# A change to a kernel

A Trainium2 kernel in Tile. Each change is traced through the code before it is run; then its result is given, and at the end why.

## The inputs

From the reference program:

~~~python
D_MODEL = 1024
BATCH = 1
SEQ = 512
DEPTH = 2
MEM_LEN = 256
HEAD_DIM = 64
DIFF_HEADS = 4
DIFF_QK = 32
DIFF_V = 2 * DIFF_QK
MLA_HEADS = 4
MLA_Q_RANK = 256
MLA_KV_RANK = 128
MLA_NOPE = 64
MLA_ROPE = 32
MLA_V = 64
SWA_Q_HEADS = 8
SWA_KV_HEADS = 2
SWA_GROUP = SWA_Q_HEADS // SWA_KV_HEADS
SWA_WINDOW = 128
D_MIX = DIFF_HEADS * DIFF_V + MLA_HEADS * MLA_V + SWA_Q_HEADS * HEAD_DIM
IN_SIZES = [DIFF_HEADS * 2 * DIFF_QK, DIFF_HEADS * 2 * DIFF_QK, DIFF_HEADS * DIFF_V,
            MLA_Q_RANK, MLA_KV_RANK, MLA_ROPE,
            SWA_Q_HEADS * HEAD_DIM, SWA_KV_HEADS * HEAD_DIM, SWA_KV_HEADS * HEAD_DIM]
D_IN = sum(IN_SIZES)
IN_SPLITS = [int(v) for v in np.cumsum(IN_SIZES)[:-1]]
X_HEADS = 4
X_HEAD_DIM = D_MODEL // X_HEADS
D_FF = -(-8 * D_MODEL // (3 * 256)) * 256
N_ALIBI = DIFF_HEADS + SWA_Q_HEADS
QBLK = 128
ROPE_THETA = 10000.0
EPS = 1e-6
N_MEM = 256
MIX_HALF = D_MODEL // 2
A_HEADS = 4
A_HEAD_DIM = MIX_HALF // A_HEADS
PAD_MULTIPLE = 2048
def setup_inputs(seed=0):
    out = dict(first_inputs(seed))
    for name, value in second_inputs(seed + 1).items():
        if name != "x":
            out[name + "_2"] = value
    return out
def setup_inputs(seed=0):
    import zlib
    import numpy as np
    out = dict(_drawn_inputs(seed))
    spreads = {}
    factors = {'diff_head_g': 2.928,
     'mla_q_norm_g': 8.0,
     'mla_kv_norm_g': 8.0,
     'g_x_pre': 3.226,
     'g_x_post': 2.923,
     'g_ffn_pre': 2.871,
     'g_ffn_post': 3.966,
     'mem_norm_g_2': 8.0,
     'mix_norm_g_2': 4.55,
     'xattn_norm_g_2': 8.0,
     'mlp_norm_g_2': 4.621,
     'ev_q_norm_g_2': 8.0,
     'ev_k_norm_g_2': 8.0,
     'ev_conv_b_2': 3.495,
     'ev_gate_a_b_2': 8.0,
     'ev_gate_x_b_2': 8.0,
     'od_scale_2': 4.84,
     'xa_q_norm_g_2': 8.0,
     'xa_k_norm_g_2': 8.0}
    for name, (base, spread) in spreads.items():
        noise = np.random.default_rng([zlib.crc32(name.encode()), seed]).standard_normal(out[name].shape)
        drawn = base * np.exp(spread * noise) if base else spread * noise
        out[name] = __import__('jax').numpy.asarray(drawn.astype(out[name].dtype))
    for name, factor in factors.items():
        out[name] = (out[name] * factor).astype(out[name].dtype)
    return out
~~~

## The kernel

This version passes the check below. Parts that the changes do not touch are left out, as marked.

~~~python
import math
from contextlib import ExitStack
import numpy as np
import concourse.bass as bass
import concourse.tile as tile
from concourse import mybir
from concourse._compat import with_exitstack
F32 = mybir.dt.float32
F32R = mybir.dt.float32r
I32 = mybir.dt.int32
AF = mybir.ActivationFunctionType
ALU = mybir.AluOpType
AX = mybir.AxisListType
P = 128
S = 512
NT = S // P
D = 1024
KD = D // P
MEM = 256
# ... lines 20 to 37 left out
for _ in range(4):
# ... lines 39 to 43 left out
    cols = {}
# ... lines 45 to 48 left out
    sl = np.zeros((P, 6))
# ... lines 50 to 79 left out
def two_blocks(ctx: ExitStack, tc: tile.TileContext, I, out):
# ... lines 81 to 95 stand in the diff
        cnt[0] += 1
# ... lines 97 to 114 stand in the diff
    nsm = _SMALL.shape[1]
# ... lines 116 to 120 left out
    ident = cs("ident")
# ... lines 122 to 127 left out
    def load_x(src, after=None):
# ... lines 129 to 133 left out
    def load_bcast(row, after=None):
        t = r4([P, D], F32, "gb")
        hold(t, after)
# ... lines 137 to 143 stand in the diff
        v = sm(n, "var")
        if add is None:
            nc.gpsimd.tensor_scalar(v, ssq, inv, EPS, op0=ALU.mult, op1=ALU.add)
        else:
            nc.vector.scalar_tensor_tensor(
                out=v, in0=ssq, scalar=inv, in1=add, op0=ALU.mult, op1=ALU.add)
        r = sm(n, "rstd")
        nc.gpsimd.tensor_tensor(out=r, in0=v, in1=nhalf[:, :n], op=ALU.pow)
        return r
# ... lines 153 to 171 stand in the diff
            (eng or nc.vector).tensor_tensor(out=l, in0=src, in1=h.bitcast(F32), op=ALU.subtract)
        else:
            nc.scalar.activation(h, src, AF.Copy, scale=gain)
            nc.vector.scalar_tensor_tensor(
                out=l, in0=src, scalar=gain, in1=h.bitcast(F32), op0=ALU.mult, op1=ALU.subtract)
    def sq_halves(src, h, ssq):
        for hf in range(2):
# ... lines 179 to 188 left out
    def norm_halves(src, gb, out_half, tag, ssq=None, h=None):
        if h is None:
            h = [r2([P, S], F32, "h") for _ in range(2)]
        if ssq is None:
            ssq = sm(2, "ssq")
            sq_halves(src, h, ssq)
        r = rstd2(ssq, 1.0 / D)
        for j in range(2):
            a, b = j * 512, j * 512 + 512
            nc.vector.scalar_tensor_tensor(
                out=h[j], in0=src[:, a:b], scalar=r, in1=gb[:, a:b], op0=ALU.mult, op1=ALU.mult)
            pt = ps(tag, "tr")
# ... lines 201 to 211 stand in the diff
            prenorm_tile(x[t], gb, act, t, tag)
        return act
    def load_chunk(pieces, nk=2, ncols=512):
        raw = rawp.tile([P, nk, ncols], F32, tag="raw", name=nm("raw"))
        for (p0, p1), (c0, c1), ap in pieces:
            nc.sync.dma_start(out=raw[p0:p1, :, c0:c1], in_=ap)
        H = wp.tile([P, nk, ncols], F32R, tag="w", name=nm("wH"))
        L = wp.tile([P, nk, ncols], F32R, tag="w", name=nm("wL"))
# ... lines 220 to 222 left out
    def cols_of(w, ranges, row0=0, nk=2):
        n = sum(b - a for a, b in ranges)
        def src(kc):
            pieces, c = [], 0
            for a, b in ranges:
                r0 = row0 + kc * nk * P
                ap = w[r0:r0 + nk * P, a:b].rearrange("(k p) n -> p k n", p=P)
                pieces.append(((0, P), (c, c + b - a), ap))
                c += b - a
            return load_chunk(pieces, nk, n)
        src.nk = nk
        return src, n
    def three(o, wh, wl, ah, al, first, last, a_mode):
        if a_mode:
            mm(o, wh, ah, first, False)
            mm(o, wh, al, False, False)
            mm(o, wl, ah, False, last)
        else:
# ... lines 241 to 247 stand in the diff
        nk = getattr(src, "nk", 2)
        nkc = act.nk // nk
        banks = banks_of(tag, len(groups), "pA")
        ch = {}
        for a, b in ([(0, T // 2), (T // 2, T)] if halves else [(0, T)]):
            for kc in range(nkc):
                if kc not in ch:
                    ch[kc] = src(kc)
                H, L = ch[kc]
                for g, (c0, c1) in enumerate(groups):
                    for k2 in range(nk):
                        k = kc * nk + k2
                        three(banks[g][:, a:b], H[:, k2, c0:c1], L[:, k2, c0:c1],
# ... lines 261 to 267 stand in the diff
        nk = getattr(src, "nk", 2)
        nkc = act.nk // nk
        korder = korder or list(range(nkc))
        banks = banks_of(tag, nt, "pB")
        ch = {}
        def go(t, i):
            if i not in ch:
                ch[i] = src(korder[i])
            H, L = ch[i]
            for k2 in range(nk):
                k = korder[i] * nk + k2
                three(banks[t][:, :b - a], H[:, k2, a:b], L[:, k2, a:b],
                      act.h(k, t * P, (t + 1) * P), act.l(k, t * P, (t + 1) * P),
                      i == 0 and k2 == 0, i == nkc - 1 and k2 == nk - 1, False)
        if t_outer:
            for t in range(nt):
                for i in range(nkc):
                    go(t, i)
                evac(t, banks[t])
        else:
            for i in range(nkc):
                for t in range(nt):
                    go(t, i)
            for t in range(nt):
                evac(t, banks[t])
    def slab_AB(srcn, act, a_groups, evac_a, b_cols, evac_b):
# ... lines 294 to 304 stand in the diff
        q = [sm(2, "ssq2") for _ in range(NT)]
# ... lines 306 to 312 stand in the diff
                    nc.scalar.activation(junk, yt, AF.Square, accum_out=q[t][:, hf:hf + 1])
                    eng = nc.gpsimd if hf == 0 else nc.vector
                    eng.tensor_tensor(out=yt, in0=yt, in1=gb[:, a:b], op=ALU.mult)
                else:
                    nc.scalar.activation(junk, bank, AF.Square, accum_out=q[t][:, hf:hf + 1])
                    nc.vector.tensor_tensor(out=yt, in0=bank, in1=gb[:, a:b], op=ALU.mult)
                if hf == 1:
                    r = rstd2(q[t], 1.0 / D)
                    ssq = sm(2, "ssqx")
                    h = [r2([P, S], F32, "h") for _ in range(2)] if nxt is not None else None
# ... lines 323 to 337 stand in the diff
            a, b = hf * 512, hf * 512 + 512
            def f(t, bank):
                xs = x[t][:, a:b]
                nc.vector.tensor_tensor(out=xs, in0=bank, in1=xs, op=ALU.add)
                if nxt is not None:
                    junk = r2([P, S], F32, "sqj")
                    nc.scalar.activation(junk, xs, AF.Square, accum_out=q[t][:, hf:hf + 1])
# ... lines 345 to 353 stand in the diff
    def distances():
        pos = I["positions"]
        pp = sm(NT, "pos_p", I32)
# ... lines 357 to 381 left out
        pp = sm(NT, "pos_p", I32)
# ... lines 383 to 412 left out
    def mem_norm(memrow, grow, after=None):
        gb = load_bcast(grow, after)
        act = Act(8, MEM, "mem")
        for t in range(MEM // P):
# ... lines 417 to 433 stand in the diff
            slab_A(cols_of(wkv, [(h * 256, h * 256 + 256)], nk=4), act, ev, tag)
# ... lines 435 to 451 stand in the diff
                        nc.tensor.transpose(pt[:, i * 256 + t * P:i * 256 + (t + 1) * P],
                                            kn[t][:, gg * P:(gg + 1) * P], ident)
# ... lines 454 to 457 left out
    def head_norm(bank, dst, nh, hd):
        ssq = sm(nh, "hssq")
# ... lines 460 to 462 left out
        r = rstd_of(ssq, nh, 1.0 / hd)
        for h in range(nh):
            nc.vector.tensor_scalar(dst[:, h * hd:(h + 1) * hd], bank[:, h * hd:(h + 1) * hd],
# ... lines 466 to 494 stand in the diff
        cos, sin = tabs
# ... lines 496 to 506 left out
        nc.vector.tensor_reduce(out=lsum, in_=lpr.rearrange("p (a b) -> p a b", a=2),
# ... lines 508 to 521 stand in the diff
        nc.vector.tensor_scalar(hg, hg, 1.0 - lam_init, None, op0=ALU.mult)
# ... lines 523 to 528 left out
        def ev_cq(g, bank):
            H, L = r2([P, S], F32R, "cqH"), r2([P, S], F32R, "cqL")
            put_hl(H, L, bank, gain=qsc[:, 2 + g:3 + g])
            for r in range(2):
                h = 2 * g + r
                move(sq[h // 4][0:64, h % 4, :], H[64 * r:64 * r + 64, :])
                move(sq[h // 4][64:128, h % 4, :], L[64 * r:64 * r + 64, :])
# ... lines 536 to 542 stand in the diff
            r = rstd_of(ssq, 1, 1.0 / n)
            nc.vector.tensor_scalar(lat, bank[:, c0:c0 + n], r, None, op0=ALU.mult)
            tp = ps(tag, "ltr")
            for k in range(n // P):
                nc.tensor.transpose(tp[:, k * P:(k + 1) * P], lat[:, k * P:(k + 1) * P], ident)
            for k in range(n // P):
                h, l = dst(k)
                put_hl(h[:, t * P:(t + 1) * P], l[:, t * P:(t + 1) * P], tp[:, k * P:(k + 1) * P],
                       gain=gains[:, k:k + 1])
# ... lines 552 to 577 left out
        vt = [r4([P, 2, 384], F32, "vt") for _ in range(2)]
        ckH, ckL = r2([P, S], F32R, "ckvH"), r2([P, S], F32R, "ckvL")
# ... lines 580 to 586 stand in the diff
            return vt[kt // 2][:, kt % 2, 256 + g * 64:256 + (g + 1) * 64]
        stacks = []
        def slab_diff(j):
            dq, dk = a8([P, 4, S], F32R, "dq"), a8([P, 4, S], F32R, "dk")
            def ev(g, bank):
                H, L = r2([P, S], F32R, "dH"), r2([P, S], F32R, "dL")
# ... lines 593 to 600 left out
        mix = Act(8, S, "mix")
        ndt = distances()
        slope8 = cs("swaslope")
        def swa_tile(t):
            k0, k1 = max(0, (t - 1) * P), min(S, (t + 2) * P)
            n = k1 - k0
            nkt = n // P
            m0 = k0 - (t - 1) * P
# ... lines 609 to 626 stand in the diff
                nc.vector.tensor_tensor(out=nmm, in0=nmx, in1=nsink[:, 4 * g:4 * g + 4], op=ALU.min)
                dd = sm(4, "dd")
                nc.gpsimd.tensor_tensor(out=dd, in0=nmm, in1=sink[:, 4 * g:4 * g + 4], op=ALU.add)
                es = sm(4, "es")
# ... lines 631 to 656 stand in the diff
        swa_tile(0)
        swa_tile(1)
        slab_diff(1)
# ... lines 660 to 675 stand in the diff
                        nc.vector.tensor_tensor_reduce(
                            out=pm[m], in0=sc, in1=ndt[t], scale=-DIFF_SLOPES[h], scalar=BIG,
# ... lines 678 to 682 left out
                    nc.vector.scalar_tensor_tensor(out=cc, in0=cc, scalar=ss[:, 0:1], in1=nlam,
                                                   op0=ALU.mult, op1=ALU.mult)
# ... lines 685 to 703 stand in the diff
            nc.scalar.activation(sqr, tb, AF.Square)
            ssq = sm(8, "dssq")
            nc.vector.tensor_reduce(out=ssq, in_=sqr.rearrange("p (a b) -> p a b", b=64),
# ... lines 707 to 710 left out
            rr = rstd_of(ssq, 8, 1.0 / 64, add=e0)
            on = r2([P, S], F32, "don")
# ... lines 713 to 719 stand in the diff
        diff_pair(0)
# ... lines 721 to 727 left out
        for t in range(NT):
            ts_ = slice(t * P, (t + 1) * P)
            qp = ps("mm", "mqp")
# ... lines 731 to 737 left out
            kp = ps("mm", "mkp")
# ... lines 739 to 741 left out
            nc.scalar.copy(ks[:, :, 0:64], kp3[:, :, 0:64])
            nc.gpsimd.tensor_copy(ks[:, :, 64:96],
# ... lines 744 to 750 stand in the diff
                put_hl(dst[0][:96, :, ts_], dst[1][:96, :, ts_], t3[:96], gain=scl)
# ... lines 752 to 789 stand in the diff
        wo = I["w_out"][l]
        def src_out(a):
            def src(kc):
# ... lines 793 to 797 left out
                return load_chunk([
                    ((64 * g, 64 * g + 64), (0, 512),
# ... lines 800 to 806 stand in the diff
        qT = {}
        for hf in range(2):
            qt = [r4([P, 2, S], F32, "xq") for _ in range(2)]
            def ev(g, bank, hf=hf, qt=qt):
# ... lines 811 to 814 left out
        act3, nx = next_norm(I["g_ffn_pre"][l])
# ... lines 816 to 820 left out
        accs = None
        res = None
        for ci, (s0, s1) in enumerate(chunks):
            f = Act(2 * (s1 - s0), S, "f")
            for s in range(s0, s1):
                def ev(g, bank, s=s, st={}):
# ... lines 827 to 832 left out
                    nc.scalar.activation(sg, st[j], AF.Silu)
# ... lines 834 to 840 stand in the diff
                if first:
# ... lines 842 to 853 stand in the diff
                    nx(t, ssq, h)
                    if spill is not None:
# ... lines 856 to 858 left out
    def even_layer(act):
        w = I["ev_w_in_2"][0]
# ... lines 861 to 873 stand in the diff
                    scalar=BIG, op0=ALU.add, op1=ALU.min, accum_out=nmx)
                ss = sm(1, "ess")
                nc.scalar.activation(p[:, :n], p[:, :n], AF.Exp, scale=-1.0, bias=nmx, accum_out=ss)
# ... lines 877 to 883 stand in the diff
                if t % 2 == 0:
# ... lines 885 to 900 stand in the diff
        nl, al = sm(4, "nl"), sm(4, "al")
# ... lines 902 to 912 left out
        nc.vector.tensor_tensor(out=lu, in0=lu, in1=z, op=ALU.add)
# ... lines 914 to 923 stand in the diff
        xc = [xcp[:, g, :] for g in range(4)]
        def ev_xr(g, bank):
            xp = r4([P, S + 4], F32, "xp")
# ... lines 927 to 930 left out
            for j in range(1, 4):
                nc.vector.scalar_tensor_tensor(
                    out=xc[g], in0=xp[:, 1 + j:1 + j + S], scalar=cw[:, 4 * j + g:4 * j + g + 1],
                    in1=xc[g], op0=ALU.mult, op1=ALU.add)
# ... lines 935 to 941 stand in the diff
            nc.scalar.activation(ti[:, g, :], px, AF.Tanh, scale=0.5, bias=hxb[:, g:g + 1])
# ... lines 943 to 961 left out
        def ev_gate(g, bank):
# ... lines 963 to 971 left out
            put_hl(mix.h(4 + g), mix.l(4 + g), gx, eng=nc.gpsimd)
        slab_A(cols_of(w, [(2048, 2560)]), act, ev_gate)
# ... lines 974 to 985 stand in the diff
        v = a8([P, 4, S], F32, "ev")
        def ev_v(t, bank):
            nc.scalar.copy(v[:, t, :], bank)
        slab_B(cols_of(w, [(1024, 1536)]), act, ev_v)
        logc = a8([P, 4, S], F32, "logc")
        nc.sync.dma_start(out=logc, in_=I["c_logc"].rearrange("(k p) n -> p k n", p=P))
# ... lines 992 to 998 stand in the diff
        return act2, kv
    def odd_layer():
        gb = load_bcast(I["mix_norm_g_2"][1])
# ... lines 1002 to 1004 left out
        for t in range(NT):
            def put(j, p3, t=t):
                if j == 0:
# ... lines 1008 to 1014 stand in the diff
# ... lines 1015 to 1018 left out
        for g, wnd in enumerate(POOL_WINDOWS):
# ... lines 1020 to 1036 left out
            dT.append(e)
# ... lines 1038 to 1044 stand in the diff
                        mm(o[:, gg * 256:(gg + 1) * 256], dT[g][:, k, t * P:(t + 1) * P],
# ... lines 1046 to 1052 left out
    def second_rest(l, act2, kv, last):
        kT, v = kv
        oT = Act(8, S, "yo")
# ... lines 1056 to 1068 stand in the diff
                qT[(2 * hf + g // 2, g % 2)] = qt[g // 2][:, g % 2, :]
            cross_heads([2 * hf, 2 * hf + 1], lambda h, kk: qT[(h, kk)], kT, v, oT)
        act3, nx = next_norm(I["mlp_norm_g_2"][l])
        wo = I["xa_w_o_2"][l]
        out_residual([cols_of(wo, [(0, 512)]), cols_of(wo, [(512, 1024)])], oT, None, nx)
        w1, w2 = I["mlp_w1_2"][l], I["mlp_w2_2"][l]
        for c in range(4):
            f = Act(8, S, "m")
            for s in range(2):
                def ev(g, bank, s=s):
                    k = 4 * s + g
                    rl = r2([P, S], F32, "rl")
                    nc.scalar.activation(rl, bank, AF.Relu)
# ... lines 1082 to 1088 stand in the diff
                out_residual(srcs, f)
            else:
                out_residual(srcs, f, None, last)
# ... lines 1092 to 1098 left out
    act2, kv = even_layer(act)
    second_rest(0, act2, kv, None)
    act2, kv = odd_layer()
# ... lines 1102 to 1129 left out
~~~

## The check

Each version is built for the chip and then run in the instruction-level simulator with its race detector on. The run must end, and the outputs must be finite and agree with the reference within bounds. A version can fail by a data race, a semaphore race, a deadlock, NaN or inf, wrong values, a read of memory that it has not written, or a refusal by the build. The simulator fills memory that was never written with NaN and refuses most reads of bytes that still belong to an earlier tile. Tile gives a tile its slot at its first write; tiles of one tag take their slots in the order in which the code first writes them, while other ready work may be reordered; a deadlock over slots is found when the kernel is built.

## Change 1, to the kernel above

~~~diff
--- before.py
+++ after.py
@@ -81,15 +81,19 @@
     nc = tc.nc
     ctx.enter_context(nc.allow_non_contiguous_dma(reason="column slices"))
     const = ctx.enter_context(tc.tile_pool(name="const", bufs=1))
-    a8p = ctx.enter_context(tc.tile_pool(name="a8", bufs=10))
-    ring = ctx.enter_context(tc.tile_pool(name="ring", bufs=11))
-    r2p = ctx.enter_context(tc.tile_pool(name="r2", bufs=11))
+    a8p = ctx.enter_context(tc.tile_pool(name="a8", bufs=8))
+    ring = ctx.enter_context(tc.tile_pool(name="ring", bufs=10))
+    r2p = ctx.enter_context(tc.tile_pool(name="r2", bufs=6))
+    pp_ = ctx.enter_context(tc.tile_pool(name="pp", bufs=8))
+    ptp = ctx.enter_context(tc.tile_pool(name="ptp", bufs=2))
     wp = ctx.enter_context(tc.tile_pool(name="wp", bufs=10))
     rawp = ctx.enter_context(tc.tile_pool(name="raw", bufs=3))
-    smp = ctx.enter_context(tc.tile_pool(name="sm", bufs=40))
+    smp = ctx.enter_context(tc.tile_pool(name="sm", bufs=24))
+    slp = ctx.enter_context(tc.tile_pool(name="sl", bufs=14))
     rop = ctx.enter_context(tc.tile_pool(name="ro", bufs=3))
-    mmp = ctx.enter_context(tc.tile_pool(name="mmp", bufs=2, space=bass.MemoryType.PSUM))
-    atp = ctx.enter_context(tc.tile_pool(name="atp", bufs=6, space=bass.MemoryType.PSUM))
+    PS = bass.MemoryType.PSUM
+    psp = {n: ctx.enter_context(tc.tile_pool(name="ps" + n, bufs=b, space=PS))
+           for n, b in (("mm", 2), ("sc", 3), ("tp", 2), ("ob", 1))}
     drp = ctx.enter_context(tc.tile_pool(name="drp", bufs=1, space=bass.MemoryType.DRAM))
     cnt = [0]
     def nm(s):
@@ -97,18 +101,25 @@
         return f"{s}_{cnt[0]}"
     def r4(shape, dtype=F32, s="r4"):
         return ring.tile(shape, dtype, tag="r4", name=nm(s))
+    def pt8(shape, dtype=F32, s="pt"):
+        return ptp.tile(shape, dtype, tag="pt", name=nm(s))
+    def p2(shape, dtype=F32, s="p"):
+        return pp_.tile(shape, dtype, tag="p", name=nm(s))
     def a8(shape, dtype=F32, s="a8"):
         return a8p.tile(shape, dtype, tag="a8", name=nm(s))
     def r2(shape, dtype=F32, s="r2"):
         return r2p.tile(shape, dtype, tag="r2", name=nm(s))
     def sm(n, s="sm", dtype=F32):
         return smp.tile([P, n], dtype, tag="sm", name=nm(s))
+    def sl(n, s="sl", dtype=F32):
+        return slp.tile([P, n], dtype, tag="sl", name=nm(s))
     def ro(n, s="ro"):
         return rop.tile([P, n], F32, tag="ro", name=nm(s))
     def ps(tag, s="ps"):
-        return (mmp if tag == "mm" else atp).tile([P, 512], F32, tag=tag, name=nm(s))
+        return psp[tag].tile([P, 512], F32, tag=tag, name=nm(s))
     def banks_of(kind, n, s):
-        tags = ["mm", "mm", "att", "att"] if kind == "mix" else [kind] * 4
+        tags = {"A": ["mm", "mm", "tp", "tp"], "B": ["sc", "sc", "sc", "ob"],
+                "mm": ["mm", "mm"]}[kind]
         return [ps(tags[i], s) for i in range(n)]
     def mm(o, a, b, start, stop_):
         nc.tensor.matmul(o, a, b, start=start, stop=stop_)
@@ -137,7 +148,7 @@
         nc.sync.dma_start(out=t, in_=row.partition_broadcast(P))
         return t
     def load_col(row, n, s="gcol"):
-        t = sm(n, s)
+        t = sl(n, s)
         nc.sync.dma_start(out=t, in_=row.rearrange("(k p) -> p k", p=P))
         return t
     def rstd_of(ssq, n, inv, add=None):
@@ -153,19 +164,21 @@
     class Act:
         def __init__(self, nk=8, ntok=S, s="act"):
             self.nk, self.ntok = nk, ntok
+            self.per = 4 if ntok == S else 8
+            new = a8 if ntok == S else pt8
             self.H, self.L = [], []
-            for a in range(0, nk, 4):
-                n = min(4, nk - a)
-                if ntok == S:
-                    self.H.append(a8([P, n, ntok], F32R, s + "H"))
-                    self.L.append(a8([P, n, ntok], F32R, s + "L"))
-                else:
-                    self.H.append(r4([P, n, ntok], F32R, s + "H"))
-                    self.L.append(r4([P, n, ntok], F32R, s + "L"))
+            for a in range(0, nk, self.per):
+                n = min(self.per, nk - a)
+                self.H.append(new([P, n, ntok], F32R, s + "H"))
+                self.L.append(new([P, n, ntok], F32R, s + "L"))
+        def part(self, ts, j):
+            if self.per == 4:
+                return ts[j]
+            return ts[0][:, 4 * j:4 * j + 4]
         def h(self, k, a=0, b=None):
-            return self.H[k // 4][:, k % 4, a:self.ntok if b is None else b]
+            return self.H[k // self.per][:, k % self.per, a:self.ntok if b is None else b]
         def l(self, k, a=0, b=None):
-            return self.L[k // 4][:, k % 4, a:self.ntok if b is None else b]
+            return self.L[k // self.per][:, k % self.per, a:self.ntok if b is None else b]
     def put_hl(h, l, src, gain=None, eng=None):
         if gain is None:
             nc.scalar.copy(h, src)
@@ -201,11 +214,12 @@
             for i in range(4):
                 nc.tensor.transpose(pt[:, i * P:(i + 1) * P], h[j][:, i * P:(i + 1) * P], ident)
             out_half(j, pt.rearrange("p (k n) -> p k n", k=4))
-    def prenorm_tile(src, gb, act, t, tag="att", ssq=None, h=None):
+    def prenorm_tile(src, gb, act, t, tag="tp", ssq=None, h=None):
         def put(j, p3):
-            put_hl(act.H[j][:, :, t * P:(t + 1) * P], act.L[j][:, :, t * P:(t + 1) * P], p3)
+            put_hl(act.part(act.H, j)[:, :, t * P:(t + 1) * P],
+                   act.part(act.L, j)[:, :, t * P:(t + 1) * P], p3)
         norm_halves(src, gb, put, tag, ssq, h)
-    def prenorm(row, tag="att"):
+    def prenorm(row, tag="tp"):
         gb = load_bcast(row)
         act = Act()
         for t in range(NT):
@@ -241,7 +255,7 @@
             mm(o, ah, wh, first, False)
             mm(o, ah, wl, False, False)
             mm(o, al, wh, False, last)
-    def slab_A(srcn, act, evac, tag="mix", halves=False, groups=None):
+    def slab_A(srcn, act, evac, tag="A", halves=False, groups=None):
         src, n = srcn
         T = act.ntok
         groups = groups or [(i * P, (i + 1) * P) for i in range(n // P)]
@@ -261,7 +275,7 @@
                               act.h(k, a, b), act.l(k, a, b), k == 0, k == act.nk - 1, True)
         for g in range(len(groups)):
             evac(g, banks[g])
-    def slab_B(srcn, act, evac, tag="mix", cols=None, t_outer=False, korder=None):
+    def slab_B(srcn, act, evac, tag="A", cols=None, t_outer=False, korder=None):
         src, n = srcn
         nt = act.ntok // P
         a, b = cols or (0, n)
@@ -294,11 +308,10 @@
         src, n = srcn
         ch = [src(kc) for kc in range(act.nk // 2)]
         hold = lambda kc: ch[kc]
-        slab_B((hold, n), act, evac_b, "mix", cols=b_cols)
-        slab_A((hold, n), act, evac_a, "att", groups=a_groups)
+        slab_B((hold, n), act, evac_b, "B", cols=b_cols)
+        slab_A((hold, n), act, evac_a, "mm", groups=a_groups)
     def y_tiles():
-        prs = [a8([P, 2, D], F32, "y") for _ in range(NT // 2)]
-        return [prs[t // 2][:, t % 2, :] for t in range(NT)]
+        return [[p2([P, S], F32, "y") for _ in range(2)] for _ in range(NT)]
     def out_postnorm(srcs, act, grow, korder=None, nxt=None, accs=None, after=None):
         gb = load_bcast(grow, after)
         y = accs or y_tiles()
@@ -306,7 +319,7 @@
         def evac(hf):
             a, b = hf * 512, hf * 512 + 512
             def f(t, bank):
-                yt = y[t][:, a:b]
+                yt = y[t][hf]
                 junk = r2([P, S], F32, "sqj")
                 if accs is not None:
                     nc.vector.tensor_tensor(out=yt, in0=bank, in1=yt, op=ALU.add)
@@ -323,15 +336,15 @@
                     for c in range(2):
                         xs = x[t][:, c * 512:c * 512 + 512]
                         nc.vector.scalar_tensor_tensor(
-                            out=xs, in0=y[t][:, c * 512:c * 512 + 512], scalar=r, in1=xs,
+                            out=xs, in0=y[t][c], scalar=r, in1=xs,
                             op0=ALU.mult, op1=ALU.add)
                         if nxt is not None:
                             nc.scalar.activation(h[c], xs, AF.Square, accum_out=ssq[:, c:c + 1])
                     if nxt is not None:
                         nxt(t, ssq, h)
             return f
-        slab_B(srcs[0], act, evac(0), "mix", korder=korder)
-        slab_B(srcs[1], act, evac(1), "att", t_outer=True, korder=korder)
+        slab_B(srcs[0], act, evac(0), "A", korder=korder)
+        slab_B(srcs[1], act, evac(1), "B", t_outer=True, korder=korder)
     def out_residual(srcs, act, korder=None, nxt=None):
         q = [sm(2, "ssqr") for _ in range(NT)] if nxt is not None else None
         def evac(hf):
@@ -345,9 +358,9 @@
                     if hf == 1:
                         nxt(t, q[t], None)
             return f
-        slab_B(srcs[0], act, evac(0), "mix", korder=korder)
-        slab_B(srcs[1], act, evac(1), "att", t_outer=nxt is not None, korder=korder)
-    def next_norm(row, tag="mm", after=None):
+        slab_B(srcs[0], act, evac(0), "A", korder=korder)
+        slab_B(srcs[1], act, evac(1), "B", t_outer=nxt is not None, korder=korder)
+    def next_norm(row, tag="tp", after=None):
         gb = load_bcast(row, after)
         act = Act()
         return act, (lambda t, ssq, h: prenorm_tile(x[t], gb, act, t, tag, ssq, h))
@@ -417,17 +430,20 @@
             m = r4([P, D], F32, "memraw")
             hold(m, after)
             nc.sync.dma_start(out=m, in_=memrow[t * P:(t + 1) * P, :])
-            prenorm_tile(m, gb, act, t, "att")
+            prenorm_tile(m, gb, act, t, "tp")
         return act
     def mem_v(act, wkv, tag):
-        v = [[r2([P, 512], F32, "xv") for _ in range(2)] for _ in range(2)]
+        v = [r4([P, 2, 512], F32, "xv") for _ in range(2)]
         for hf in range(2):
             def ev(t, bank, hf=hf):
-                nc.scalar.copy(v[t][hf], bank)
+                nc.scalar.copy(v[t][:, hf, :], bank)
             slab_B(cols_of(wkv, [(D + hf * 512, D + hf * 512 + 512)]), act, ev, tag)
         return v
+    def kT_tiles():
+        pr = [r4([P, 4, MEM], F32, "xk") for _ in range(2)]
+        return [pr[h // 2][:, 2 * (h % 2):2 * (h % 2) + 2, :] for h in range(4)]
     def kv_first(act, wkv, tag="mm"):
-        kT = [r2([P, 2, MEM], F32, "xk") for _ in range(4)]
+        kT = kT_tiles()
         for h in range(4):
             def ev(g, bank, h=h):
                 nc.scalar.copy(kT[h][:, g, :], bank[:, :MEM])
@@ -435,17 +451,17 @@
         return kT, mem_v(act, wkv, tag)
     def kv_second(act, wkv, qg, kg, tag="mm"):
         gk, gq = load_col(kg, 2), load_col(qg, 2)
-        g2 = sm(2, "g2")
+        g2 = sl(2, "g2")
         nc.vector.scalar_tensor_tensor(
             out=g2, in0=gk, scalar=X_SCALE, in1=gq, op0=ALU.mult, op1=ALU.mult)
-        kT = [r2([P, 2, MEM], F32, "xk") for _ in range(4)]
+        kT = kT_tiles()
         for hf in range(2):
             kn = [r2([P, 512], F32, "kn") for _ in range(2)]
             def ev(t, bank):
                 head_norm(bank, kn[t], 2, 256)
             slab_B(cols_of(wkv, [(hf * 512, hf * 512 + 512)]), act, ev, tag)
             for g in range(2):
-                pt = ps("att", "ktr")
+                pt = ps("tp", "ktr")
                 for i in range(2):
                     gg = 2 * g + i
                     for t in range(2):
@@ -466,29 +482,29 @@
                                     r[:, h:h + 1], None, op0=ALU.mult)
     def cross_heads(heads, qT, kT, v, oT):
         for h in heads:
-            pt = r4([P, 2, S], F32, "xpt")
+            pt = pt8([P, 2, S], F32, "xpt")
             for t in range(NT):
-                sc = ps("att", "xs")
+                sc = ps("sc", "xs")
                 for kk in range(2):
                     mm(sc[:, :MEM], qT(h, kk)[:, t * P:(t + 1) * P],
                        kT[h][:, kk, :], kk == 0, kk == 1)
                 nm_ = sm(1, "xnm")
                 nc.vector.tensor_reduce(out=nm_, in_=sc[:, :MEM], op=ALU.max, axis=AX.X, negate=True)
-                p = r2([P, MEM], F32, "xp")
+                p = p2([P, MEM], F32, "xp")
                 ss = sm(1, "xss")
                 nc.scalar.activation(p, sc[:, :MEM], AF.Exp, bias=nm_, accum_out=ss)
                 rr = sm(1, "xrr")
                 nc.vector.reciprocal(rr, ss)
                 nc.vector.tensor_scalar(p, p, rr, None, op0=ALU.mult)
-                tp = ps("att", "xtr")
+                tp = ps("tp", "xtr")
                 for kk in range(2):
                     nc.tensor.transpose(tp[:, kk * P:(kk + 1) * P], p[:, kk * P:(kk + 1) * P], ident)
                 nc.vector.tensor_copy(pt[:, :, t * P:(t + 1) * P],
                                       tp[:, :256].rearrange("p (k n) -> p k n", k=2))
             for m in range(2):
-                o = ps("att", "xo")
+                o = ps("ob", "xo")
                 for kk in range(2):
-                    mm(o, v[kk][h // 2][:, (h % 2) * 256 + m * P:(h % 2) * 256 + (m + 1) * P],
+                    mm(o, v[kk][:, h // 2, (h % 2) * 256 + m * P:(h % 2) * 256 + (m + 1) * P],
                        pt[:, kk, :], kk == 0, kk == 1)
                 put_hl(oT.h(2 * h + m), oT.l(2 * h + m), o)
     def first_layer(l, act, tabs, xsrc, nxt_row, spill):
@@ -508,14 +524,14 @@
                                 op=ALU.add, axis=AX.X)
         lex = sm(2, "lex")
         nc.scalar.activation(lex, lsum, AF.Exp)
-        nlam = sm(1, "nlam")
+        nlam = sl(1, "nlam")
         nc.vector.tensor_tensor(out=nlam, in0=lex[:, 1:2], in1=lex[:, 0:1], op=ALU.subtract)
         nc.vector.tensor_scalar(nlam, nlam, -lam_init, None, op0=ALU.add)
-        sink = sm(8, "sink")
+        sink = sl(8, "sink")
         nc.sync.dma_start(out=sink, in_=I["swa_sinks"][l].partition_broadcast(P))
-        nsink = sm(8, "nsink")
+        nsink = sl(8, "nsink")
         nc.vector.tensor_scalar(nsink, sink, -1.0, None, op0=ALU.mult)
-        hg = sm(1, "hg")
+        hg = sl(1, "hg")
         hrow = I["diff_head_g"][l].rearrange("(p k) -> p k", k=1)
         nc.sync.dma_start(out=hg[0:64, :], in_=hrow)
         nc.sync.dma_start(out=hg[64:128, :], in_=hrow)
@@ -536,7 +552,7 @@
         slab_A(cols_of(w, [(1184, 1696)]), act, ev_cq, halves=True)
         cqH, cqL = r4([P, 2, S], F32R, "cqTH"), r4([P, 2, S], F32R, "cqTL")
         krot = const.tile([P, NT, 32], F32, name=nm("krot"))
-        def latent(bank, c0, n, dst, gains, t, tag="att"):
+        def latent(bank, c0, n, dst, gains, t, tag="tp"):
             lat = r2([P, n], F32, "lat")
             ssq = sm(1, "lssq")
             nc.scalar.activation(lat, bank[:, c0:c0 + n], AF.Square, accum_out=ssq)
@@ -580,7 +596,7 @@
         def ev_s1(t, bank):
             nc.scalar.copy(vt[t // 2][:, t % 2, :], bank[:, 0:384])
             latent(bank, 384, 128, lambda k: (ckH, ckL), gkv, t)
-        slab_B(cols_of(w, [(512, 768), (1824, 1952), (1024, 1152)]), act, ev_s1)
+        slab_B(cols_of(w, [(512, 768), (1824, 1952), (1024, 1152)]), act, ev_s1, "B")
         def va(kt, h):
             return vt[kt // 2][:, kt % 2, h * 64:(h + 1) * 64]
         def vc(kt, g):
@@ -609,18 +625,19 @@
             ndm = r2([P, 384], F32, "ndm")
             nc.gpsimd.tensor_tensor(out=ndm[:, :n], in0=ndt[t][:, k0:k1],
                                     in1=cs("swamask")[:, m0:m0 + n], op=ALU.add)
-            ob = ps("att", "swo")
+            ob = ps("ob", "swo")
             for g in range(2):
-                pr = [r4([P, 2, 384], F32, "swp") for _ in range(2)]
+                pr = [p2([P, 384], F32, "swp") for _ in range(4)]
+                pt = pt8([P, 3, S], F32, "swpt")
                 nmx = sm(4, "nmx")
                 for i in range(4):
                     h = 4 * g + i
-                    sc = ps("att", "sws")
+                    sc = ps("sc", "sws")
                     for part in range(2):
                         mm(sc[:, :n], sq[g][:, i, t * P:(t + 1) * P], sk[:, 2 * g + part, k0:k1],
                            part == 0, part == 1)
                     nc.vector.tensor_tensor_reduce(
-                        out=pr[i // 2][:, i % 2, :n], in0=sc[:, :n], in1=ndm[:, :n],
+                        out=pr[i][:, :n], in0=sc[:, :n], in1=ndm[:, :n],
                         scale=-SWA_SLOPES[h], scalar=BIG, op0=ALU.add, op1=ALU.min,
                         accum_out=nmx[:, i:i + 1])
                 nmm = sm(4, "nmm")
@@ -631,26 +648,26 @@
                 nc.scalar.activation(es, dd, AF.Exp)
                 ss = sm(4, "ss")
                 for i in range(4):
-                    pp = pr[i // 2][:, i % 2, :n]
+                    pp = pr[i][:, :n]
                     nc.scalar.activation(pp, pp, AF.Exp, scale=-1.0, bias=nmm[:, i:i + 1],
                                          accum_out=ss[:, i:i + 1])
                 rr = sm(4, "rr")
                 nc.vector.tensor_tensor(out=rr, in0=ss, in1=es, op=ALU.add)
                 nc.vector.reciprocal(rr, rr)
                 for i in range(4):
-                    pp = pr[i // 2][:, i % 2, :n]
+                    pp = pr[i][:, :n]
                     nc.vector.tensor_scalar(pp, pp, rr[:, i:i + 1], None, op0=ALU.mult)
                 for kt in range(nkt):
-                    tp = ps("att", "swt")
+                    tp = ps("tp", "swt")
                     for i in range(4):
                         nc.tensor.transpose(tp[:, i * P:(i + 1) * P],
-                                            pr[i // 2][:, i % 2, kt * P:(kt + 1) * P], ident)
-                    pt = r2([P, S], F32, "swpt")
+                                            pr[i][:, kt * P:(kt + 1) * P], ident)
                     if kt % 2 == 0:
-                        nc.scalar.copy(pt, tp)
+                        nc.scalar.copy(pt[:, kt, :], tp)
                     else:
-                        nc.vector.tensor_copy(pt, tp)
-                    mm(ob[64 * g:64 * g + 64, :], vc(k0 // P + kt, g), pt, kt == 0, kt == nkt - 1)
+                        nc.vector.tensor_copy(pt[:, kt, :], tp)
+                    mm(ob[64 * g:64 * g + 64, :], vc(k0 // P + kt, g), pt[:, kt, :],
+                       kt == 0, kt == nkt - 1)
             o3 = ob.rearrange("p (i n) -> p i n", i=4)
             put_hl(mix.H[1][:, :, t * P:(t + 1) * P], mix.L[1][:, :, t * P:(t + 1) * P], o3)
         slab_diff(0)
@@ -660,16 +677,16 @@
         swa_tile(2)
         swa_tile(3)
         def diff_pair(j):
-            s0all = sm(8, "s0all")
-            ob = ps("mm", "dfo")
+            s0all = sl(8, "s0all")
+            ob = ps("ob", "dfo")
             for r in range(2):
                 h = 2 * j + r
-                pt = [r4([P, 2, S], F32, "dpt") for _ in range(2)]
+                pt = pt8([P, 4, S], F32, "dpt")
                 for t in range(NT):
-                    pm = [r2([P, S], F32, "dp") for _ in range(2)]
+                    pm = [p2([P, S], F32, "dp") for _ in range(2)]
                     ss = sm(2, "dss")
                     for m in range(2):
-                        sc = ps("att", "dfs")
+                        sc = ps("sc", "dfs")
                         dq, dk = stacks[j]
                         mm(sc, dq[:, 2 * r + m, t * P:(t + 1) * P], dk[:, 2 * r + m, :], True, True)
                         nmx = sm(1, "dnm")
@@ -685,19 +702,18 @@
                     nc.gpsimd.tensor_copy(s0all[:, t * 2 + r:t * 2 + r + 1], ss[:, 0:1])
                     nc.vector.scalar_tensor_tensor(out=pm[0], in0=pm[1], scalar=cc,
                                                    in1=pm[0], op0=ALU.mult, op1=ALU.add)
-                    tp = ps("att", "dft")
+                    tp = ps("tp", "dft")
                     for kt in range(4):
                         nc.tensor.transpose(tp[:, kt * P:(kt + 1) * P],
                                             pm[0][:, kt * P:(kt + 1) * P], ident)
                     t3 = tp.rearrange("p (k n) -> p k n", k=4)
-                    for c in range(2):
-                        nc.scalar.copy(pt[c][:, :, t * P:(t + 1) * P], t3[:, 2 * c:2 * c + 2, :])
+                    nc.scalar.copy(pt[:, :, t * P:(t + 1) * P], t3)
                 for kt in range(4):
-                    mm(ob[64 * r:64 * r + 64, :], va(kt, h), pt[kt // 2][:, kt % 2, :],
+                    mm(ob[64 * r:64 * r + 64, :], va(kt, h), pt[:, kt, :],
                        kt == 0, kt == 3)
             oT = r2([P, S], F32, "doT")
             nc.scalar.copy(oT, ob)
-            tb = ps("att", "dtb")
+            tb = ps("tp", "dtb")
             for t in range(NT):
                 nc.tensor.transpose(tb[:, t * P:(t + 1) * P], oT[:, t * P:(t + 1) * P], ident)
             sqr = r2([P, S], F32, "dsq")
@@ -713,7 +729,7 @@
             nc.vector.tensor_tensor(
                 out=on.rearrange("p (a b) -> p a b", b=64), in0=tb.rearrange("p (a b) -> p a b", b=64),
                 in1=rr.unsqueeze(2).to_broadcast([P, 8, 64]), op=ALU.mult)
-            tf = ps("att", "dtf")
+            tf = ps("tp", "dtf")
             for t in range(NT):
                 nc.tensor.transpose(tf[:, t * P:(t + 1) * P], on[:, t * P:(t + 1) * P], ident)
             put_hl(mix.h(j), mix.l(j), tf, gain=hg)
@@ -744,7 +760,7 @@
                                   krot[:, t, :].unsqueeze(1).to_broadcast([P, 4, 32]))
             nc.scalar.copy(mv[:, t, :].rearrange("p (h d) -> p h d", h=4), kp3[:, :, 64:128])
             for src, dst, scl in ((qs, mqT, MLA_SCALE), (ks, mkT, None)):
-                tp = ps("att", "mtr")
+                tp = ps("tp", "mtr")
                 for h in range(4):
                     nc.tensor.transpose(tp[:96, h * P:(h + 1) * P], src[:, h, :], ident)
                 t3 = tp.rearrange("p (h n) -> p h n", h=4)
@@ -752,38 +768,36 @@
         diff_pair(1)
         marks = {}
         for j in range(2):
-            ob = ps("mm", "mo")
+            ob = ps("ob", "mo")
             for r in range(2):
                 h = 2 * j + r
-                pt = [r4([P, 2, S], F32, "mpt") for _ in range(2)]
+                pt = pt8([P, 4, S], F32, "mpt")
                 for t in range(NT):
-                    sc = ps("att", "ms")
+                    sc = ps("sc", "ms")
                     three(sc, mkT[0][:96, h, :], mkT[1][:96, h, :],
                           mqT[0][:96, h, t * P:(t + 1) * P], mqT[1][:96, h, t * P:(t + 1) * P],
                           True, True, False)
                     nmx = sm(1, "mnm")
                     nc.vector.tensor_reduce(out=nmx, in_=sc, op=ALU.max, axis=AX.X, negate=True)
-                    p = r2([P, S], F32, "mp")
+                    p = p2([P, S], F32, "mp")
                     ss = sm(1, "mss")
                     nc.scalar.activation(p, sc, AF.Exp, bias=nmx, accum_out=ss)
                     rr = sm(1, "mrr")
                     nc.vector.reciprocal(rr, ss)
                     marks[(h, t)] = rr
                     nc.vector.tensor_scalar(p, p, rr, None, op0=ALU.mult)
-                    tp = ps("att", "mt")
+                    tp = ps("tp", "mt")
                     for kt in range(4):
                         nc.tensor.transpose(tp[:, kt * P:(kt + 1) * P], p[:, kt * P:(kt + 1) * P],
                                             ident)
                     t3 = tp.rearrange("p (k n) -> p k n", k=4)
-                    for c in range(2):
-                        if t % 2 == 0:
-                            nc.scalar.copy(pt[c][:, :, t * P:(t + 1) * P], t3[:, 2 * c:2 * c + 2, :])
-                        else:
-                            nc.vector.tensor_copy(pt[c][:, :, t * P:(t + 1) * P],
-                                                  t3[:, 2 * c:2 * c + 2, :])
+                    if t % 2 == 0:
+                        nc.scalar.copy(pt[:, :, t * P:(t + 1) * P], t3)
+                    else:
+                        nc.vector.tensor_copy(pt[:, :, t * P:(t + 1) * P], t3)
                 for kt in range(4):
                     mm(ob[64 * r:64 * r + 64, :], mv[:, kt, h * 64:(h + 1) * 64],
-                       pt[kt // 2][:, kt % 2, :], kt == 0, kt == 3)
+                       pt[:, kt, :], kt == 0, kt == 3)
             put_hl(mix.h(2 + j), mix.l(2 + j), ob)
         mact = mem_norm(I["mem"][0], I["g_x_mem"][l], marks[(2, 0)])
         load_x(xsrc, marks[(3, 0)])
@@ -800,7 +814,7 @@
                      wo[512 + g * 256 + i0 * 64:512 + g * 256 + (i0 + 2) * 64, a:a + 512].rearrange(
                          "(k p) n -> p k n", p=64)) for g in range(2)])
             return src, 512
-        act2, nx = next_norm(I["g_x_pre"][l], "att", marks[(3, 3)])
+        act2, nx = next_norm(I["g_x_pre"][l], "tp", marks[(3, 3)])
         out_postnorm([src_out(0), src_out(512)], mix, I["g_mix_post"][l], [2, 3, 0, 1], nx, after=marks[(3, 2)])
         kT, v = kv_first(mact, I["w_xkv"][l])
         oT = Act(8, S, "xo")
@@ -834,7 +848,7 @@
                     nc.vector.tensor_tensor(out=sg, in0=st[g], in1=sg, op=ALU.mult)
                     put_hl(f.h(k), f.l(k), sg, eng=nc.gpsimd)
                 slab_A(cols_of(wi, [(s * 256, s * 256 + 256), (D_FF + s * 256, D_FF + s * 256 + 256)]),
-                       act3, ev, tag=("mix", "att")[s % 2], halves=(s == 0))
+                       act3, ev, tag=("A", "B")[s % 2], halves=(s == 0))
             srcs = [cols_of(wf, [(hf * 512, hf * 512 + 512)], row0=s0 * 256) for hf in range(2)]
             if ci < len(chunks) - 1:
                 first = accs is None
@@ -842,12 +856,12 @@
                     accs = y_tiles()
                 for hf in range(2):
                     def ev(t, bank, hf=hf, first=first):
-                        a = accs[t][:, hf * 512:hf * 512 + 512]
+                        a = accs[t][hf]
                         if first:
                             nc.scalar.copy(a, bank)
                         else:
                             nc.vector.tensor_tensor(out=a, in0=bank, in1=a, op=ALU.add)
-                    slab_B(srcs[hf], f, ev, tag=("mix", "att")[hf])
+                    slab_B(srcs[hf], f, ev, tag=("A", "B")[hf])
             else:
                 res, nx = next_norm(nxt_row)
                 def nxs(t, ssq, h, nx=nx):
@@ -861,13 +875,13 @@
         qg, kg = load_col(I["ev_q_norm_g_2"][0], 1), load_col(I["ev_k_norm_g_2"][0], 1)
         mix = Act(8, S, "emix")
         def dil_head(h):
-            pt = a8([P, 4, S], F32, "ept")
+            pt = pt8([P, 4, S], F32, "ept")
             for t in range(NT):
                 n = (t + 1) * P
-                sc = ps("att", "es")
+                sc = ps("sc", "es")
                 mm(sc[:, :n], qT[0][:, h, t * P:(t + 1) * P], kTt[0][:, h, :n],
                    True, True)
-                p = r2([P, S], F32, "ep")
+                p = p2([P, S], F32, "ep")
                 nmx = sm(1, "enm")
                 nc.vector.tensor_tensor_reduce(
                     out=p[:, :n], in0=sc[:, :n], in1=logc[:, t, :n], scale=-DIL_SCALE,
@@ -877,7 +891,7 @@
                 rr = sm(1, "err")
                 nc.vector.reciprocal(rr, ss)
                 nc.vector.tensor_scalar(p[:, :n], p[:, :n], rr, None, op0=ALU.mult)
-                tp = ps("att", "et")
+                tp = ps("tp", "et")
                 for kt in range(t + 1):
                     nc.tensor.transpose(tp[:, kt * P:(kt + 1) * P], p[:, kt * P:(kt + 1) * P], ident)
                 t3 = tp.rearrange("p (k n) -> p k n", k=4)
@@ -885,16 +899,16 @@
                     nc.scalar.copy(pt[:, 0:t + 1, t * P:(t + 1) * P], t3[:, 0:t + 1, :])
                 else:
                     nc.vector.tensor_copy(pt[:, 0:t + 1, t * P:(t + 1) * P], t3[:, 0:t + 1, :])
-            o = ps("att", "eo")
+            o = ps("ob", "eo")
             for kt in range(4):
                 mm(o[:, kt * P:], v[:, kt, h * P:(h + 1) * P], pt[:, kt, kt * P:], kt == 0, kt == 3)
             put_hl(mix.h(h), mix.l(h), o)
-        cw = sm(16, "cw")
+        cw = sl(16, "cw")
         nc.sync.dma_start(out=cw.rearrange("p (j g) -> p j g", j=4),
                           in_=I["ev_conv_w_2"][0].rearrange("j (g p) -> p j g", p=P))
         cb = load_col(I["ev_conv_b_2"][0], 4)
         gab, gxb = load_col(I["ev_gate_a_b_2"][0], 4), load_col(I["ev_gate_x_b_2"][0], 4)
-        hab, hxb = sm(4, "hab"), sm(4, "hxb")
+        hab, hxb = sl(4, "hab"), sl(4, "hxb")
         nc.vector.tensor_scalar(hab, gab, 0.5, None, op0=ALU.mult)
         nc.vector.tensor_scalar(hxb, gxb, 0.5, None, op0=ALU.mult)
         lam = load_col(I["ev_lambda_2"][0], 4)
@@ -914,10 +928,10 @@
         nc.vector.tensor_tensor(out=lu, in0=lu, in1=ee, op=ALU.mult)
         sp = sm(4, "sp")
         nc.vector.scalar_tensor_tensor(out=sp, in0=nl, scalar=0.0, in1=lu, op0=ALU.max, op1=ALU.add)
-        sp4, nsp4 = sm(4, "sp4"), sm(4, "nsp4")
+        sp4, nsp4 = sl(4, "sp4"), sl(4, "nsp4")
         nc.vector.tensor_scalar(sp4, sp, 4.0, None, op0=ALU.mult)
         nc.vector.tensor_scalar(nsp4, sp, -4.0, None, op0=ALU.mult)
-        wga, wgx = r2([P, 4, P], F32, "wga"), r2([P, 4, P], F32, "wgx")
+        wga, wgx = p2([P, 4, P], F32, "wga"), p2([P, 4, P], F32, "wgx")
         nc.sync.dma_start(out=wga, in_=I["ev_gate_a_w_2"][0].rearrange("g c d -> c g d"))
         nc.sync.dma_start(out=wgx, in_=I["ev_gate_x_w_2"][0].rearrange("g c d -> c g d"))
         xcp = a8([P, 4, S], F32, "xc")
@@ -935,7 +949,7 @@
         slab_A(cols_of(w, [(1536, 2048)]), act, ev_xr, halves=True)
         ta, ti, tt = (a8([P, 4, S], F32, n) for n in ("ta", "ti", "tt"))
         for g in range(4):
-            pa, px = ps("att", "ga"), ps("att", "gx")
+            pa, px = ps("sc", "ga"), ps("sc", "gx")
             mm(pa, wga[:, g, :], xc[g], True, True)
             mm(px, wgx[:, g, :], xc[g], True, True)
             nc.scalar.activation(ta[:, g, :], pa, AF.Tanh, scale=0.5, bias=hab[:, g:g + 1])
@@ -974,12 +988,12 @@
         qT, kTt = [], []
         for s, (dst, g) in enumerate(((qT, qg), (kTt, kg))):
             dst.append(a8([P, 4, S], F32, "eq"))
-            nrm = [r2([P, S], F32, "en") for _ in range(NT)]
+            nrm = [p2([P, S], F32, "en") for _ in range(NT)]
             def ev(t, bank, nrm=nrm):
                 head_norm(bank, nrm[t], 4, P)
             slab_B(cols_of(w, [(s * 512, s * 512 + 512)]), act, ev)
             for h in range(4):
-                tp = ps("att", "etr")
+                tp = ps("tp", "etr")
                 for t in range(NT):
                     nc.tensor.transpose(tp[:, t * P:(t + 1) * P], nrm[t][:, h * P:(h + 1) * P], ident)
                 nc.scalar.activation(dst[0][:, h, :], tp, AF.Copy, scale=g)
@@ -992,7 +1006,7 @@
         for h in range(4):
             dil_head(h)
         mact = mem_norm(I["mem_2"][0], I["mem_norm_g_2"])
-        act2, nx = next_norm(I["xattn_norm_g_2"][0], "att")
+        act2, nx = next_norm(I["xattn_norm_g_2"][0])
         wo = I["ev_w_out_2"][0]
         out_residual([cols_of(wo, [(0, 512)]), cols_of(wo, [(512, 1024)])], mix, [2, 3, 0, 1], nx)
         kv = kv_second(mact, I["xa_w_kv_2"][0], I["xa_q_norm_g_2"][0], I["xa_k_norm_g_2"][0])
@@ -1008,7 +1022,7 @@
                     nc.scalar.copy(hTt[j][:, :, t * P:(t + 1) * P], p3)
                 else:
                     nc.vector.tensor_copy(hTt[j][:, :, t * P:(t + 1) * P], p3)
-            norm_halves(x[t], gb, put, "att")
+            norm_halves(x[t], gb, put, "tp")
         pw = a8([P, 4, 2, 256], F32, "pw")
         for g in range(4):
             nc.sync.dma_start(out=pw[:, g], in_=I["od_pool_w_2"][0, g].rearrange("(k p) n -> p k n", p=P))
@@ -1038,7 +1052,7 @@
         act2, nx = next_norm(I["xattn_norm_g_2"][1])
         for t in range(NT):
             for hf in range(2):
-                o = ps("att", "po")
+                o = ps("sc", "po")
                 for gg in range(2):
                     g = 2 * hf + gg
                     for k in range(2):
@@ -1056,13 +1070,13 @@
         qT = {}
         wq = I["xa_w_q_2"][l]
         for hf in range(2):
-            nrm = [r2([P, S], F32, "yn") for _ in range(NT)]
+            nrm = [p2([P, S], F32, "yn") for _ in range(NT)]
             def ev(t, bank, nrm=nrm):
                 head_norm(bank, nrm[t], 2, 256)
             slab_B(cols_of(wq, [(hf * 512, hf * 512 + 512)]), act2, ev)
             qt = [r4([P, 2, S], F32, "yq") for _ in range(2)]
             for g in range(4):
-                tp = ps("att", "ytr")
+                tp = ps("tp", "ytr")
                 for t in range(NT):
                     nc.tensor.transpose(tp[:, t * P:(t + 1) * P], nrm[t][:, g * P:(g + 1) * P], ident)
                 nc.scalar.copy(qt[g // 2][:, g % 2, :], tp)
@@ -1082,7 +1096,7 @@
                     nc.vector.tensor_tensor(out=rl, in0=rl, in1=rl, op=ALU.mult)
                     put_hl(f.h(k), f.l(k), rl, eng=nc.gpsimd)
                 c0 = c * 1024 + s * 512
-                slab_A(cols_of(w1, [(c0, c0 + 512)]), act3, ev, tag=("mix", "att")[s],
+                slab_A(cols_of(w1, [(c0, c0 + 512)]), act3, ev, tag=("A", "B")[s],
                        halves=(c == 0 and s == 0))
             srcs = [cols_of(w2, [(hf * 512, hf * 512 + 512)], row0=c * 1024) for hf in range(2)]
             if c < 3:
~~~

### Trace

1. The hunks, in order.
 - Pools: a8 10→8, ring 11→10, r2 11→6, sm 40→24. New are pp 8, ptp 2 and sl 14. PSUM goes from mm 2 plus att 6 to mm 2, sc 3, tp 2, ob 1.
 - Helpers: `pt8`, `p2` and `sl` are added, and `banks_of` knows only kinds A, B and mm.
 - `load_col` goes to sl. `Act` with 256 tokens becomes one 8-part tile for H and one for L in ptp, with `part` as accessor.
 - Slabs: defaults are A, and the second halves use B. `slab_AB` uses B then mm.
 - `y_tiles`: eight 2 KiB tiles in pp instead of two in a8.
 - `mem_v` and `kT_tiles`: moved from r2 to r4, two tiles each.
 - Cross, swa, diff, MLA and dil heads: probabilities go to pp, transposed ones to ptp, and banks to sc, tp, ob.
 - Long-lived small columns go to sl. `wga`, `wgx` and the `nrm` lists go to pp. The MLP tags become A and B.

2. PSUM: 2 + 3 + 2 + 1 = 8 banks of 2 KiB, which the Trainium skill's PSUM page gives as all there are per partition. `[P, 512]` F32 is one bank. This fits.

3. Kinds: does any printed call still pass "mix" or "att"? The FFN and MLP pass `("A", "B")`, and memory slabs pass "mm" with two groups or two token tiles. `banks_of("mm", 2)` indexes a list of two. The `slab_AB` call is left out, so its group count is not judged.

4. `latent` takes tp while its slab's banks are live. `ev_s1` now names "B", so banks are sc, sc, sc, ob and tp stays free. `out_postnorm` with `t_outer` likewise runs on B while `prenorm_tile` takes tp.

5. pp: the y tiles fill all 8 slots. In `out_postnorm` nothing else takes pp until the residual is added. In swa, `pr` is 4 per group, 8 for two. In the even layer, `wga`, `wgx` and four `nrm` make 6. No cycle there.

6. ptp: memory H and L fill both slots (8·256·4 = 8 KiB). `pt[:, kt, kt * P:]` in `dil_head` reads only columns from query tiles t ≥ kt, and those were written by `pt[:, 0:t + 1, ...]`. No unwritten bytes.

7. Space in the large pools.
 - Before: 80 + 44 + 22 + 40 + 12 = 198 KiB.
 - After: a8 64, ring 40, r2 12, pp 16, ptp 16, wp 40, raw 12, which is 200 KiB.
 - The constants are left out, so the total against about 208 KiB cannot be formed; growth is 2 KiB less the smaller sm pool.

8. a8 in the even layer, eight slots. `act` is 4; `xc`, `ta`, `ti`, `tt` bring it to 8. The scan lines are left out; `ev_gate` needs two of those four free for mix H[1] and L[1]. Then come act 4, mix 2 and the two `eq` tiles, again 8. `v` is written by `ev_v` after every matmul on `act`, since `slab_B` evacuates last, so `act` frees four slots first. Later `v`, `logc`, mix H[0] and L[0] make 8 with mix 2 and eq 2. It fits exactly.

9. a8 in the MLP: act3 4 plus f 4 = 8. The next f waits for the old one, whose readers stand earlier in the code. This closes.

10. a8 in the first layer, around the MLA preparation. Who is live after `diff_pair(0)`?
 - mix: `mix.H[1]` and `mix.L[1]` were written in `swa_tile(0)`; `mix.h(0)` and `mix.l(0)` in `diff_pair(0)` give H[0] and L[0]. Four tiles, held until the output projection.
 - `stacks[1]`: `dq, dk = a8(...), a8(...)`, two tiles, read only in `diff_pair(1)`. Two more.
 - That is 6 of 8.

11. The preparation loop comes next, before `diff_pair(1)`. It writes `dst[0][:96, :, ts_]` and `dst[1][:96, :, ts_]` for `mqT` and `mkT`. Their allocation lines are left out and the diff does not alter them. The shapes are forced by use: `mkT[0][:96, h, :]` with 4 heads and 512 tokens is 4·512·4 = 8 KiB per partition, and there are four such tiles. Which old pool could hold them? Ring at 8 KiB a slot would be 88 KiB, for 242 KiB in all. Const would need 32 KiB over the 198. Both exceed 208 KiB. Only a8 has fitting slots, so barring aliases of older tiles they are a8.

12. The count is then mix 4 + stacks[1] 2 + mqT 2 + mkT 2 = 10. The old pool held exactly 10; the new one holds 8.

13. Can the shortage resolve by waiting, as in step 8? By hand, with tp at 2 slots:
 - t = 0, q: the transposes fill tp slot 0, `put_hl` writes mqT H and L. a8 is now 8 of 8. tp slot 0 is released.
 - t = 0, k: a tp slot is filled; `put_hl` into mkT needs a ninth a8 slot and stalls, holding that bank.
 - t = 1, q: the other tp slot is filled and evacuated to mqT.
 - t = 1, k: that slot is filled and stalls too. Both tp slots are held.
 - t = 2, q and everything later on tp cannot be first written.

14. What frees an a8 slot? Either `dq`/`dk` of stacks[1] after `diff_pair(1)`, or mix at the output projection. `diff_pair(1)` draws `tp = ps("tp", "dft")` per query tile, behind all eight `mtr` tiles in tag order. Its score matmuls can run early on sc, but for r = 0 only as far as the pp slots allow, and the `dk` slices of r = 1 are read after those. So the stacks likely stay live. The cycle is then likely: mkT waits for an a8 slot, the slot waits for `diff_pair(1)`, that waits for tp, and tp waits for mkT.

15. Does the earlier part of the layer cycle as well? For `slab_diff(0)` and `slab_diff(1)` the evacuation goes through r2 tiles, so the mm banks free and the `act` matmuls of `slab_diff(1)` can run ahead, which releases four slots. That point can resolve; the MLA one likely cannot.

16. r4 in the cross phase: xk 2, xv 2, two xq at a time, plus x if it lives there, make 10 of 10. The second xq pair's tp banks come after the first pair's cross heads in tag order, so no cycle arises.

17. Weighing: races and unwritten reads found none. The one fault is the likely slot cycle of steps 12 to 14, if the MLA stacks are a8 tiles, as their size requires. The forecast is a deadlock over slots found at the build; the residual doubt is the unprinted allocation.

Verdict before the run: it deadlocks (chance of passing: 27 in 100).

### Result

The version passed the check.

## Why change 1 passed

A near version deadlocked:

~~~text
DeadlockException: Deadlock detected!
Tile ltr_156_941 (needed by I-942, InstMatmult from kernel.py::563) is waiting for a slot of tag 'tp' of pool 'pstp' (bufs=2); all of that tag's slots are held by pB_138_802, pB_139_803.
Tile wH_457_1956 (needed by I-1958, InstTensorCopy from kernel.py::234) is waiting for a slot of tag 'w' of pool 'wp' (bufs=10); all of that tag's slots are held by wH_197_1033, wH_200_1064, wH_285_1379, wH_288_1410, wH_454_1950, wL_198_1034, wL_201_1065, wL_286_1380, wL_289_1411, wL_455_1951.
[cut]
~~~

From that version to this one:

~~~diff
--- before.py
+++ after.py
@@ -309,6 +309,6 @@
         ch = [src(kc) for kc in range(act.nk // 2)]
         hold = lambda kc: ch[kc]
-        slab_B((hold, n), act, evac_b, "A", cols=b_cols)
-        slab_A((hold, n), act, evac_a, "B", groups=a_groups)
+        slab_B((hold, n), act, evac_b, "B", cols=b_cols)
+        slab_A((hold, n), act, evac_a, "mm", groups=a_groups)
     def y_tiles():
         return [[p2([P, S], F32, "y") for _ in range(2)] for _ in range(NT)]
@@ -597,5 +597,5 @@
             nc.scalar.copy(vt[t // 2][:, t % 2, :], bank[:, 0:384])
             latent(bank, 384, 128, lambda k: (ckH, ckL), gkv, t)
-        slab_B(cols_of(w, [(512, 768), (1824, 1952), (1024, 1152)]), act, ev_s1)
+        slab_B(cols_of(w, [(512, 768), (1824, 1952), (1024, 1152)]), act, ev_s1, "B")
         def va(kt, h):
             return vt[kt // 2][:, kt % 2, h * 64:(h + 1) * 64]
~~~

The change shrinks the transpose banks to two: `("tp", 2)`. Kind "A" takes both (`["mm", "mm", "tp", "tp"]`), while `latent` draws `ps(tag, "ltr")` with tag "tp" inside the slab's evacuation. The line that keeps this right is the call ending in `act, ev_s1, "B")`: its banks are sc, sc, sc, ob, so both tp slots stay open.

The near version omitted that "B". Its message has `ltr_156_941` waiting for tp, held by `pB_138_802` and `pB_139_803`. The numbering fits `ev_s1`: after pB_139, four chunks of three names reach 151, then lat, lssq, var, rstd, ltr reach 156, the transpose of t = 0.

Banks 2 and 3 likely cannot drain first. `ckH` and `ckL` are first written after that transpose, and the next `lat` comes later on the same r2 tag, so under Tile's first-write order it waits too. The near diff also moves `slab_AB` to "B" and "mm"; its evacuation lines are not printed. The wait on tag 'w' is likely a consequence.

The rule comes from the message and Tile's slot order: an evacuation must not need a slot that later banks of its own slab hold, when those banks cannot drain before it. The old kernel had six att banks, two in the slab.

On a chip. No chip run of this version is shown, and a pass in the simulator leaves that open.

The trace in hindsight. The chain of steps 11 to 14 went wrong at its end, with "So the stacks likely stay live". Step 11 concluded "barring aliases of older tiles they are a8" by adding pool sizes, and step 12 turned that into "10; the new one holds 8". No printed line allocates `mqT` or `mkT`, so the count was an inference, and step 17 still gave it as the one fault.

Step 4 reached the real risk: "`ev_s1` now names "B", so banks are sc, sc, sc, ob and tp stays free". It did not run the alternative, two tp slots against a slab of kind "A" whose evacuation transposes, so the decisive line got one sentence. Setting `banks_of` beside `latent(..., tag="tp")` and the r2 order of `lat`, `ckH` and `ckL` would have shown that this hunk removes a cycle. The space sums in step 7 recount correctly, at 198 and 200 KiB, though its growth figure leaves out the new sl pool of 14 slots.

To carry over. When a PSUM pool is split by role, list for each slab the banks it holds and the banks its evacuation draws, and check that the first evacuation does not wait on banks that only later ones free. A shortage counted from tiles whose allocation is not printed stays a doubt.
